# A change to a kernel

A Trainium2 kernel in raw Bass. Each change is traced through the code before it is run; then its result is given, and at the end why.

## The inputs

From the reference program:

~~~python
D_MODEL = 1024
BATCH = 1
SEQ = 128
DEPTH = 2
DEC_BATCH = 1
DEC_SEQ = 128
PAST_LEN = 128
GRID_W = 64
D_CONV = 512
N_HEADS = 8
HEAD_DIM = 64
V_DIM = 2 * HEAD_DIM
ATTN_W = N_HEADS * V_DIM
AXIS_DIM = HEAD_DIM // 2
ROPE_BASE = 10000.0
Q_BLOCK = 128
D_FF = 2816
N_EXPERTS = 8
TOP_K = 2
D_FF_EXPERT = 1408
N_DENSE = (DEPTH + 1) // 2
N_MOE = DEPTH // 2
ALPHA = (2 * DEPTH) ** 0.25
BETA = (8 * DEPTH) ** -0.25
LN_EPS = 1e-5
D_IN = 3 * D_CONV + 3 * ATTN_W + 2 * D_MODEL
IN_SPLITS = [D_CONV, 2 * D_CONV, 3 * D_CONV, 3 * D_CONV + ATTN_W, 3 * D_CONV + 2 * ATTN_W,
             3 * D_CONV + 3 * ATTN_W, 3 * D_CONV + 3 * ATTN_W + D_MODEL]
kernel_name = 'hybrid_diffusion_conv_diffattn_step'
_drawn_inputs = setup_inputs
def setup_inputs(seed: int = 0) -> dict:
    key = jax.random.key(seed)
    ks = iter(jax.random.split(key, 40))
    def nrm(shape, scale):
        return jax.random.normal(next(ks), shape, jnp.float32) * scale
    d = D_MODEL
    return {
        'x_prompt': nrm((BATCH, SEQ, d), 1.0),
        'x_sample': nrm((DEC_BATCH, DEC_SEQ, d), 1.0),
        'cache_k': nrm((DEC_BATCH, DEPTH, N_HEADS, PAST_LEN, V_DIM), 1.0),
        'cache_v': nrm((DEC_BATCH, DEPTH, N_HEADS, PAST_LEN, V_DIM), 1.0),
        'c': nrm((DEC_BATCH, d), 1.0),
        'c_ctx': nrm((d,), 1.0),
        'ln_in_g': 1.0 + nrm((d,), 0.02),
        'ln_in_b': nrm((d,), 0.02),
        'ada_w': nrm((DEPTH, d, 6 * d), 0.5 * d ** -0.5),
        'ada_b': nrm((DEPTH, 6 * d), 0.02),
        'w_in': nrm((DEPTH, d, D_IN), d ** -0.5),
        'conv_w': nrm((DEPTH, 3, D_CONV), 0.5),
        'conv_b': nrm((DEPTH, D_CONV), 0.02),
        'w_conv_out': nrm((DEPTH, D_CONV, d), D_CONV ** -0.5),
        'lam_q1': nrm((DEPTH, HEAD_DIM), 0.1),
        'lam_k1': nrm((DEPTH, HEAD_DIM), 0.1),
        'lam_q2': nrm((DEPTH, HEAD_DIM), 0.1),
        'lam_k2': nrm((DEPTH, HEAD_DIM), 0.1),
        'subln_g': 1.0 + nrm((DEPTH, V_DIM), 0.02),
        'w_attn_out': nrm((DEPTH, ATTN_W, d), ATTN_W ** -0.5),
        'w_out': nrm((DEPTH, d, d), BETA * d ** -0.5),
        'ln1_g': 1.0 + nrm((DEPTH, d), 0.02),
        'ln1_b': nrm((DEPTH, d), 0.02),
        'ln2_g': 1.0 + nrm((DEPTH, d), 0.02),
        'ln2_b': nrm((DEPTH, d), 0.02),
        'ffn_w_gate': nrm((N_DENSE, d, D_FF), d ** -0.5),
        'ffn_w_up': nrm((N_DENSE, d, D_FF), d ** -0.5),
        'ffn_w_down': nrm((N_DENSE, D_FF, d), BETA * D_FF ** -0.5),
        'moe_router': nrm((N_MOE, d, N_EXPERTS), d ** -0.5),
        'moe_w_gate': nrm((N_MOE, N_EXPERTS, d, D_FF_EXPERT), d ** -0.5),
        'moe_w_up': nrm((N_MOE, N_EXPERTS, d, D_FF_EXPERT), d ** -0.5),
        'moe_w_down': nrm((N_MOE, N_EXPERTS, D_FF_EXPERT, d), BETA * D_FF_EXPERT ** -0.5),
    }
def setup_inputs(seed=0):
    import zlib
    import numpy as np
    out = dict(_drawn_inputs(seed))
    spreads = {}
    factors = {'ln_in_b': 2.677,
     'conv_b': 31.312,
     'lam_q1': 7.013,
     'lam_k1': 8.0,
     'lam_q2': 6.765,
     'lam_k2': 8.0,
     'subln_g': 39.687,
     'ln_in_g': 2.774}
    for name, (base, spread) in spreads.items():
        noise = np.random.default_rng([zlib.crc32(name.encode()), seed]).standard_normal(out[name].shape)
        drawn = base * np.exp(spread * noise) if base else spread * noise
        out[name] = __import__('jax').numpy.asarray(drawn.astype(out[name].dtype))
    for name, factor in factors.items():
        out[name] = (out[name] * factor).astype(out[name].dtype)
    return out
~~~

## The kernel

This version passes the check below. Parts that the changes do not touch are left out, as marked.

~~~python
import math
from contextlib import ExitStack
import concourse.bass as bass
from concourse import mybir
F32 = mybir.dt.float32
F32R = mybir.dt.float32r
ALU = mybir.AluOpType
ACT = mybir.ActivationFunctionType
AX_X = mybir.AxisListType.X
P = 128
D = 1024
KD = D // P
T = 128
G = 2
DEPTH = 2
# ... lines 16 to 23 left out
DENSE_PARTS = 2816 // FF
COL = 512
D_IN = 6656
IN_BLOCKS = D_IN // COL
ADA_BLOCKS = 6 * D // COL
FCOL = FF // 4
ALPHA = (2 * DEPTH) ** 0.25
EPS = 1e-5
SCALE = HD ** -0.5
SLOTS = 3
PARTS = 4
# ... lines 35 to 40 left out
B_GB, B_GC, B_U, B_Q, B_K, B_V, B_GCONV, B_GATTN = 0, 1, 2, 3, 5, 7, 9, 11
V_CW, V_CB, V_SG, V_LAYER = 0, 12, 16, 17
V_LN = V_CW + V_LAYER * DEPTH
N_VEC = 5 * DEPTH + 8 + 1
def program(nc, a, out):
    with ExitStack() as ctx:
# ... lines 47 to 57 left out
        work = sb("work", [P, IN_BLOCKS, G * COL])
# ... lines 59 to 61 left out
        biasT = sb("biasT", [P, P])
        ident = sb("ident", [P, P])
        sel = sb("sel", [4, G, 2])
        ada_rows = sb("ada_rows", [4, SLOTS, COL])
        cond = sb("cond", [P, 2 * KD])
        cond_st = sb("cond_st", [P, KD, 66], F32R)
        adaT = sb("adaT", [P, DEPTH, 6, KD, G])
# ... lines 69 to 94 left out
        before = sb("before", [P, P])
# ... lines 96 to 106 left out
        bank = [ctx.enter_context(nc.psum_tensor(f"bank{i}", [P, COL], F32)) for i in range(8)]
# ... lines 108 to 126 left out
        def blk(b, g):
            return work[:, b, g * COL:(g + 1) * COL]
# ... lines 129 to 140 left out
        def head(b0, j):
            return work[:, b0 + j // 8, (j % 8) * VD:(j % 8 + 1) * VD]
# ... lines 143 to 146 left out
        ada_out = sem("ada_out")
        in_out0 = sem("in_out0")
        in_out1 = sem("in_out1")
# ... lines 150 to 157 left out
        ada_cols, ada_kept, coef_ok = sem("ada_cols"), sem("ada_kept"), sem("coef_ok")
        xhat_t, mod_act, mod_dve, mod_hi, mod_ok = (sem(n) for n in ("xhat_t", "mod_act", "mod_dve", "mod_hi", "mod_ok"))
        gcu_ok, conv_t, conv_f, conv_hi, conv_ok = (
            sem(n) for n in ("gcu_ok", "conv_t", "conv_f", "conv_hi", "conv_ok"))
# ... lines 162 to 175 left out
        Q_ADA = ADA_BLOCKS // SLOTS
        Q_PRE = (IN_BLOCKS + 5) // SLOTS
        Q_EXPERT = 12 // SLOTS
        turn0 = [DEPTH * Q_ADA, DEPTH * Q_ADA + Q_PRE + DENSE_PARTS * Q_EXPERT]
        FULL = (COL, 4)
        KINDS = [(FCOL, 4)] * 8 + [(COL, k1 - k0) for k0, k1 in DOWN]
        def cut(kind, unit):
            n, chunks = kind
# ... lines 184 to 189 stand in the diff
        def multiplied(eng, q, s, unit=PARTS - 1):
            eng.wait_ge(parts_free, q * (PARTS * SLOTS) + (PARTS * s + unit + 1 + PARTS))
        block = ctx.enter_context(nc.Block())
        @block.sync
        def _(sp):
            def load(q, s, half, shape, src):
                if not isinstance(q, int) or q > 0:
                    sp.wait_ge(lo_done, (q - 1) * (PARTS * SLOTS) + (PARTS * s + 2 * half + 2))
                n = shape[0] * shape[1]
                dst = raw[:, s, 2 * half * UNIT:2 * half * UNIT + n].rearrange("p (k n) -> p k n", n=shape[1])
                sp.dma_start(dst, src).then_inc(raw_in[s][half], 16)
            def columns(q, s, w, c0, n):
                for half in range(2):
                    load(q, s, half, (4, n), w[half * 4 * P:(half + 1) * 4 * P, :]
                         .rearrange("(k p) n -> p k n", p=P)[:, :, bass.ds(c0, n)])
            def rows(q, s, w, k0, k1):
                for half in range(2):
                    load(q, s, half, (k1 - k0, COL), w[k0 * P:k1 * P, half * COL:(half + 1) * COL]
                         .rearrange("(k p) n -> p k n", p=P))
            def expert(q, wg, wu, wd):
                for c in range(4):
                    columns(q + 2 * c // SLOTS, 2 * c % SLOTS, wg, c * FCOL, FCOL)
                    columns(q + (2 * c + 1) // SLOTS, (2 * c + 1) % SLOTS, wu, c * FCOL, FCOL)
                for d, (k0, k1) in enumerate(DOWN):
# ... lines 214 to 230 stand in the diff
                rows(q, 2, a["w_attn_out"][l], 0, 4)
                rows(q + 1, 0, a["w_attn_out"][l], 4, 8)
                rows(q + 1, 1, a["w_out"][l], 0, 4)
                rows(q + 1, 2, a["w_out"][l], 4, 8)
                q += 2
# ... lines 236 to 239 left out
                else:
                    def one(p, e):
                        expert(p * Q_EXPERT + q, *(a[n][0, bass.ds(e, 1)].rearrange("e d f -> (e d) f")
                                                   for n in ("moe_w_gate", "moe_w_up", "moe_w_down")))
                    with sp.Fori(0, NE - 1) as p:
                        one(p, p)
                    sp.wait_ge(plan_ok, 1)
                    last_pass = sp.value_load(plan[0:1, 0:1], min_val=NE - 1, max_val=PASSES - 1)
                    with sp.Fori(NE - 1, last_pass + 1) as p:
                        one(p, sp.value_load(plan[0:1, bass.ds(p - (NE - 2), 1)], min_val=0, max_val=NE - 1))
        @block.gpsimd
        def _(pool):
            n_self = [0]
            def then(ins):
                n_self[0] += 1
                ins.then_inc(pool_s, 1)
                pool.wait_ge(pool_s, n_self[0])
# ... lines 257 to 261 left out
            pool.sem_inc(ident_ok, 1)
            then(pool.memset(sel[:, :, :], 1.0))
            then(pool.affine_select(out=sel[:, 0, :], in_=sel[:, 0, :], compare_op=ALU.not_equal, fill=0.0,
                                    base=-2, pattern=[[0, 2]], channel_multiplier=1))
            then(pool.affine_select(out=sel[:, 0, :], in_=sel[:, 0, :], compare_op=ALU.not_equal, fill=0.0,
                                    base=-3, pattern=[[0, 2]], channel_multiplier=1))
            then(pool.affine_select(out=sel[:, 1, :], in_=sel[:, 1, :], compare_op=ALU.is_ge, fill=0.0,
                                    base=-2, pattern=[[0, 2]], channel_multiplier=1))
            then(pool.memset(eps_c[:, :], EPS))
            pool.sem_inc(const_ok, 1)
# ... lines 272 to 275 left out
            pool.dma_start(bias_rows[0:DEPTH * 6 * KD, :], a["ada_b"].rearrange("l (n p) -> (l n) p", p=P)).then_inc(ld_vec, 16)
            for l in range(DEPTH):
# ... lines 278 to 294 left out
            pool.sem_inc(const_ok, 1)
            pool.dma_start(rope[:, :, :], a["rope"]).then_inc(ld_small, 16)
            pool.dma_start(r_raw[:, :, :], a["moe_router"][0].rearrange("(k p) e -> p k e", p=P)).then_inc(ld_small, 16)
            def rests(q, s, kind=FULL):
                pool.wait_ge(lo_done, q * (PARTS * SLOTS) + PARTS * s)
                for unit in range(PARTS):
                    at, n = cut(kind, unit)
# ... lines 302 to 305 left out
            def load_ln(n):
                g, b = [(a["ln_in_g"], a["ln_in_b"]), (a["ln1_g"][0], a["ln1_b"][0]), (a["ln2_g"][0], a["ln2_b"][0]),
                        (a["ln1_g"][1], a["ln1_b"][1]), (a["ln2_g"][1], a["ln2_b"][1])][n]
                pool.dma_start(ln_gb[n][:, 0, :], g.unsqueeze(0).to_broadcast([P, D])).then_inc(ld_ln, 16)
                pool.dma_start(ln_gb[n][:, 1, :], b.unsqueeze(0).to_broadcast([P, D])).then_inc(ld_ln, 16)
            def make_x(n):
# ... lines 312 to 316 left out
                pool.sem_inc(x_ok, 1)
            load_ln(0)
            for l in range(DEPTH):
                if l:
                    pool.wait_ge(lam_dot, l)
                for i, name in enumerate(("lam_q1", "lam_k1", "lam_q2", "lam_k2")):
                    pool.dma_start(lamv[:, i, :], a[name][l].unsqueeze(0).to_broadcast([P, HD])).then_inc(ld_lam, 16)
# ... lines 324 to 328 left out
                pool.wait_ge(in_out0, SLOTS + IN_BLOCKS * l + RUNS_QKV * SLOTS)
                for i, (b0, o) in enumerate(((B_K, out[2]), (B_V, out[3]))):
                    for half in range(2):
                        pool.dma_start(o[0, l, 4 * half:4 * half + 4].rearrange("h t d -> t h d"),
                                       blk(b0 + half, 0).rearrange("p (h d) -> p h d", h=4)).then_inc(kv_kept, 16)
# ... lines 334 to 343 left out
            for g in range(G):
                pool.wait_ge(x_ok, 2 * DEPTH + g + 1)
                pool.dma_start(out[g][0], x[:, g, :]).then_inc(stored, 16)
            pool.wait_ge(stored, 16 * G)
            pool.wait_ge(kv_kept, 64 * DEPTH)
        @block.scalar
        def _(act):
            act_n = [0]
            def then(ins):
                act_n[0] += 1
                ins.then_inc(act_s, 1)
                act.wait_ge(act_s, act_n[0])
            def hi(q, s, units=range(PARTS), kind=FULL):
                for unit in units:
                    at, n = cut(kind, unit)
# ... lines 359 to 362 left out
                    nc.scalar.activation(w_hi[:, unit, 0:n], raw[:, s, at:at + n], ACT.Copy).then_inc(hi_done, 1)
            def ln_std(n):
                for g in range(G):
                    act.wait_ge(stats_ok, G * n + g + 1)
                    nc.scalar.activation(sd[:, g:g + 1], mv[:, g, 1:2], ACT.Sqrt, bias=eps_c[:, 0:1]).then_inc(std_ok, 1)
            def modulate(n):
                for g in range(G):
                    act.wait_ge(xhat_t, G * n + g + 1)
                    for k in range(4):
                        ins = nc.scalar.activation(modulated[:, g, k, :], bank[2 * g][:, k * T:(k + 1) * T], ACT.Identity,
                                                   bias=modB[:, n, k, g:g + 1], scale=modA[:, n, k, g:g + 1])
# ... lines 374 to 376 left out
                    nc.scalar.activation(xT_hi[:, :, g, :], modulated[:, g, :, :], ACT.Copy).then_inc(mod_hi, 1)
# ... lines 378 to 404 left out
            def gathered(p):
                for i in range(2):
                    act.wait_ge(gx_mm, p + 1)
                    nc.scalar.activation(xT_hi[:, 4 * i:4 * i + 4, 0, :], four(bank[2 * i]), ACT.Copy).then_inc(gx_hi, 1)
            def one_pass(q, p, last):
                kinds = KINDS + [KINDS[0]]
                for j in range(12):
# ... lines 412 to 415 left out
                    if j in (2, 4, 6, 9):
# ... lines 417 to 419 left out
                        nc.scalar.activation(hT_hi[:, k0:k1, 0, :], t_bank(c)[:, 0:(k1 - k0) * T].rearrange("p (k t) -> p k t", t=T),
                                             ACT.Copy).then_inc(hT_hi_ok, 1)
                    if j == 1:
                        act.wait_ge(st_t, p + 1)
                        nc.scalar.activation(selT, bank[3][:, 0:G * T].rearrange("p (g t) -> p g t", g=G), ACT.Copy)\
# ... lines 425 to 427 left out
                    if j == 11:
                        multiplied(act, q + 3, 2, 1)
                        nc.scalar.activation(y_hi[:, 0:4], four(bank[1]), ACT.Copy).then_inc(y_hi_ok, 1)
                    if ahead:
                        hi(nq, ns, (2, 3), kinds[j + 1])
                    if j == 11:
                        multiplied(act, q + 3, 2)
                        nc.scalar.activation(y_hi[:, 4:8], four(bank[3]), ACT.Copy).then_inc(y_hi_ok, 1)
# ... lines 436 to 439 left out
            act.sem_inc(in_out0, SLOTS)
            act.sem_inc(ada_out, SLOTS)
            act.wait_ge(c_zero, 1)
            act.dma_start(c_rows[0:KD, :], a["c_ctx"].rearrange("(n p) -> n p", p=P)).then_inc(ld_c, 16)
            act.dma_start(c_rows[KD:2 * KD, :], a["c"][0].rearrange("(n p) -> n p", p=P)).then_inc(ld_c, 16)
            act.wait_ge(c_t, 1)
            nc.scalar.activation(cond[:, :], bank[7][:, 0:2 * KD], ACT.Silu).then_inc(silu_ok, 1)
            act.wait_ge(silu_ok, 1)
            act.wait_ge(cond_hi, 1)
            for g in range(G):
                nc.scalar.activation(cond_st[:, :, 2 * g:2 * g + 1], cond[:, g * KD:(g + 1) * KD].unsqueeze(2), ACT.Copy)\
                    .then_inc(cond_hi, 1)
            def ada_turn(q):
                for s in range(SLOTS):
                    hi(q + (s + 1) // SLOTS, (s + 1) % SLOTS)
                    multiplied(act, q, s)
                    nc.scalar.activation(ada_rows[:, s, :], bank[4 + s][0:4, :], ACT.Copy).then_inc(ada_out, 1)
            hi(0, 0)
# ... lines 458 to 492 stand in the diff
                conv_parts((0, 1, 2, 3))
                q0 += 1
                hi(q0, 1)
                gate(q0, 0, IN_BLOCKS - 1)
# ... lines 497 to 499 left out
                for step in range(JOBS + 4):
                    j = step
                    if j < JOBS:
# ... lines 503 to 506 left out
                        nc.scalar.activation(qkT[:, j % 2, 0:n], bank[2 + j % 2][:, 0:n], ACT.Copy).then_inc(j_qkT, 1)
                    j = step - 1
                    if 0 <= j < JOBS:
# ... lines 510 to 513 left out
                        for i in range(2):
                            ins = nc.scalar.activation(e_buf[:, j % 2, i, 0:n], s_bank(j, i)[:, 0:n], ACT.Exp,
                                                       bias=nmx[:, j % 2, i:i + 1], scale=SCALE,
# ... lines 517 to 519 left out
                    if 0 <= j < JOBS:
# ... lines 521 to 523 left out
                        nc.scalar.activation(cv[:, 0, :], head(B_Q, j), ACT.Square, accum_out=osq[:, j:j + 1]).then_inc(j_sq, 1)
                act.wait_ge(j_sq, JOBS * (l + 1))
                nc.scalar.activation(osd[:, :], osq[:, :], ACT.Sqrt, bias=eps_c[:, 0:1], scale=1.0 / VD).then_inc(osd_ok, 1)
                for i in range(4):
                    act.wait_ge(oT_t, 4 * l + i + 1)
                    nc.scalar.activation(hT_hi[:, 4 * (i // 2):4 * (i // 2) + 4, i % 2, :], four(bank[i]), ACT.Copy,
# ... lines 530 to 534 left out
                for i in range(4):
                    act.wait_ge(m_t, 4 * l + i + 1)
                    nc.scalar.activation(xT_hi[:, 4 * (i // 2):4 * (i // 2) + 4, i % 2, :], four(bank[i]), ACT.Copy)\
# ... lines 538 to 565 left out
        def _(dve):
            dve_n = [0]
            V = nc.vector
            def then(ins):
                dve_n[0] += 1
                ins.then_inc(dve_s, 1)
                dve.wait_ge(dve_s, dve_n[0])
            def lo(q, s, units=range(PARTS), kind=FULL):
                for unit in units:
                    at, n = cut(kind, unit)
                    dve.wait_ge(hi_done, q * (PARTS * SLOTS) + (PARTS * s + unit + 1))
                    at += unit // 2 * 2 * UNIT
                    V.tensor_tensor(w_lo[:, unit, 0:n], raw[:, s, at:at + n], w_hi[:, unit, 0:n].bitcast(F32),
                                    ALU.subtract).then_inc(lo_done, 1)
# ... lines 580 to 589 left out
            def rests_by_pool(q, s):
                dve.wait_ge(lo_done, q * (PARTS * SLOTS) + (PARTS * s + PARTS))
# ... lines 592 to 606 left out
            def residual_norm(n, first_half, second_half):
# ... lines 608 to 615 left out
                def add(g):
# ... lines 617 to 660 left out
            def route():
# ... lines 662 to 668 left out
                dve.sem_inc(r_max, 1)
# ... lines 670 to 673 left out
                for i, best in ((0, 3), (1, 4)):
# ... lines 675 to 679 left out
                    if i == 1:
                        then(V.tensor_tensor(one_hot[:, :, :], E(4), E(5), ALU.add))
                        dve.sem_inc(mask_ok, 1)
# ... lines 683 to 697 left out
            def make_plan():
# ... lines 699 to 718 left out
                dve.sem_inc(plan_ok, 1)
            def selection(p):
                at = bass.ds(p, 1)
# ... lines 722 to 730 left out
            def one_pass(q, p, last):
                kinds = KINDS + [KINDS[0]]
                for j in range(12):
                    nq, ns = q + (j + 1) // SLOTS, (j + 1) % SLOTS
                    ahead = j < 11 or not last
                    if ahead:
                        lo(nq, ns, (0, 1), kinds[j + 1])
# ... lines 738 to 753 left out
                    if ahead:
                        lo(nq, ns, (2, 3), kinds[j + 1])
# ... lines 756 to 766 left out
            def rotate(b):
                v = blk(b, 1).rearrange("p (m c h i) -> p m c h i", c=2, h=2, i=16)
                x1, x2 = v[:, :, :, 0, :], v[:, :, :, 1, :]
                t4 = [rope_t[:, i * 256:(i + 1) * 256].rearrange("p (m c i) -> p m c i", c=2, i=16) for i in range(4)]
                cos = rope[:, 0, :].rearrange("p (c i) -> p c i", c=2).unsqueeze(1).to_broadcast([P, 8, 2, 16])
                sin = rope[:, 1, :].rearrange("p (c i) -> p c i", c=2).unsqueeze(1).to_broadcast([P, 8, 2, 16])
# ... lines 773 to 777 left out
                then(V.tensor_tensor(x2, t4[2], t4[3], ALU.add))
            dve.sem_inc(in_out1, SLOTS)
            V.memset(c_rows, 0.0).then_inc(c_zero, 1)
            V.memset(cond_st[:, :, :].bitcast(F32), 0.0).then_inc(cond_hi, 1)
            V.memset(r_hi[:, :, :].bitcast(F32), 0.0)
            V.memset(r_lo[:, :, :].bitcast(F32), 0.0).then_inc(r_zero, 1)
            dve.wait_ge(cond_hi, 1 + G)
            for g in range(G):
# ... lines 786 to 816 stand in the diff
                ln_b = vecT[:, ln + KD:ln + 2 * KD].unsqueeze(2).to_broadcast([P, KD, G])
                V.scalar_tensor_tensor(out=modA[:, n], in0=adaT[:, l, 3 * i + 1], scalar=1.0, in1=ln_g, op0=ALU.add, op1=ALU.mult)
# ... lines 819 to 835 stand in the diff
                    dve.wait_ge(r_parts, 1)
                    V.tensor_tensor(r_lo[:, :, 0:NE], r_raw[:, :, :], r_hi[:, :, 0:NE].bitcast(F32), ALU.subtract).then_inc(r_parts, 1)
                dve.wait_ge(ld_lam, 64 * (l + 1))
                for i in range(2):
                    ins = V.tensor_tensor_reduce(out=lamv[:, 2 * i, :], in0=lamv[:, 2 * i, :], in1=lamv[:, 2 * i + 1, :], scale=1.0,
                                                 scalar=0.0, op0=ALU.mult, op1=ALU.add, accum_out=lams[:, i:i + 1])
# ... lines 842 to 852 stand in the diff
                    bias = vecT[:, V_CB + V_LAYER * l + c:V_CB + V_LAYER * l + c + 1]
                    t = bank[6 + c % 2][:, :].rearrange("p (w g t) -> p w g t", w=2, g=G)
                    then(V.tensor_copy(pad[:, :, 1:T + 1], t[:, 1]))
                    then(V.tensor_scalar(cv[:, :, :], pad[:, :, 0:T], w[0], bias, ALU.mult, ALU.add))
                    then(V.scalar_tensor_tensor(out=cv[:, :, :], in0=pad[:, :, 1:T + 1], scalar=w[1], in1=cv[:, :, :],
                                                op0=ALU.mult, op1=ALU.add))
                    then(V.scalar_tensor_tensor(out=cv[:, :, :], in0=pad[:, :, 2:T + 2], scalar=w[2], in1=cv[:, :, :],
# ... lines 860 to 880 stand in the diff
                for c in range(KC):
                    conv(c)
                    if c == 1:
                        lo(q0, 0)
                for c in range(KC):
                    dve.wait_ge(conv_hi, KC * l + c + 1)
# ... lines 887 to 892 stand in the diff
                    multiplied(dve, q0, 1, 2 * half + 1)
                    for g in range(G):
                        ins = V.tensor_tensor(blk(B_GCONV + half, g), bank[4 + 2 * g + half][:, :], blk(B_GCONV + half, g), ALU.mult)
                    ins.then_inc(conv_out, 1)
                dve.wait_ge(lam_exp, l + 1)
                then(V.tensor_tensor(lams[:, 4:5], lams[:, 3:4], lams[:, 2:3], ALU.subtract))
                then(V.tensor_scalar(lams[:, 4:5], lams[:, 4:5], -lam_init(l), None, ALU.add))
                for step in range(JOBS + 4):
# ... lines 901 to 909 left out
                    if 0 <= j < JOBS:
# ... lines 911 to 916 left out
                        V.scalar_tensor_tensor(out=p_buf[:, y, 0:n], in0=e_buf[:, y, 1, 0:n], scalar=rsum[:, y, 1:2],
                                               in1=p_buf[:, y, 0:n], op0=ALU.mult, op1=ALU.add).then_inc(j_p, 1)
# ... lines 919 to 924 left out
                    if 0 <= j < JOBS:
                        dve.wait_ge(j_o, JOBS * l + j + 1)
                        V.tensor_copy(head(B_Q, j), bank[4 + j % 2][:, 2 * T:2 * T + VD]).then_inc(j_oc, 1)
# ... lines 928 to 930 left out
                for half in range(2):
                    o = work[:, B_Q + half, :].rearrange("p (j d) -> p j d", j=8)
                    V.tensor_tensor(o, o, ors[:, 8 * half:8 * half + 8].unsqueeze(2).to_broadcast([P, 8, VD]), ALU.mult)\
                        .then_inc(on_ok, 1)
                for i in range(4):
                    dve.wait_ge(oT_hi, 4 * l + i + 1)
                    at = (slice(None), slice(4 * (i // 2), 4 * (i // 2) + 4), i % 2, slice(None))
                    V.scalar_tensor_tensor(out=hT_lo[at], in0=four(bank[i]), scalar=sublng[:, l:l + 1],
                                           in1=hT_hi[at].bitcast(F32), op0=ALU.mult, op1=ALU.subtract).then_inc(oT_ok, 1)
                rests_by_pool(q0, 2)
                lo(q0 + 1, 0)
# ... lines 942 to 948 left out
                for i in range(4):
                    dve.wait_ge(m_hi, 4 * l + i + 1)
                    at = (slice(None), slice(4 * (i // 2), 4 * (i // 2) + 4), i % 2, slice(None))
                    V.tensor_tensor(xT_lo[at], four(bank[i]), xT_hi[at].bitcast(F32), ALU.subtract).then_inc(m_ok, 1)
# ... lines 953 to 976 left out
            dve.wait_ge(ld_ln, 32 * (2 * DEPTH + 1))
            for g in range(G):
                dve.wait_ge(xhat_ok, G * 2 * DEPTH + g + 1)
                then(V.tensor_tensor(x[:, g, :], xhat[:, g, :], ln_gb[2 * DEPTH][:, 0, :], ALU.mult))
                V.tensor_tensor(x[:, g, :], x[:, g, :], ln_gb[2 * DEPTH][:, 1, :], ALU.add).then_inc(x_ok, 1)
        @block.tensor
        def _(pe):
# ... lines 984 to 1003 left out
            def columns(q, s, units, outs, n):
                for unit in units:
                    unit_ready(q, s, unit)
                    for k in range(2):
                        kk = 2 * unit + k
                        for g, o in enumerate(outs):
                            ins = mm3(o, xT_hi[:, kk, g, :], xT_lo[:, kk, g, :], part(w_hi, unit, k, n),
                                      part(w_lo, unit, k, n), kk == 0, kk == KD - 1)
                    ins.then_inc(parts_free, 1)
            def rows(q, s, outs, lhs_hi, lhs_lo, k0, k1, start, stop):
                first = cut((1, k1 - k0), 0)[1]
# ... lines 1015 to 1041 left out
            def expert(q, ec, start, stop, norm):
# ... lines 1043 to 1050 left out
                for j in range(8):
                    jq, js, c = q + j // SLOTS, j % SLOTS, j // 2
                    if j % 2 == 0:
                        if c:
                            pe.wait_ge(g_silu, ec * 4 + c)
                        outs = [bank[g][:, 0:FCOL] for g in range(G)]
# ... lines 1057 to 1063 left out
                    else:
                        if c:
                            pe.wait_ge(hT_ok, ec * 4 + c)
                        outs = [bank[2 + g][:, 0:FCOL] for g in range(G)]
# ... lines 1068 to 1082 left out
            def scatter(p, last):
                pe.wait_ge(st_ok, p + 1)
                pe.wait_ge(y_ok, p * 2 + 2)
                for half in range(2):
                    for g in range(G):
                        at = slice(4 * half, 4 * half + 4)
# ... lines 1089 to 1092 left out
            def one_pass(q, p, first, last):
                hc = (p + DENSE_PARTS) * 4
                for j in range(8):
                    jq, js, c = q + j // SLOTS, j % SLOTS, j // 2
                    if j % 2 == 0:
# ... lines 1098 to 1101 left out
                        columns(jq, js, (0, 1), [bank[0][:, 0:FCOL]], FCOL)
                        if c:
                            transpose_h(c - 1, hc, p)
                        columns(jq, js, (2, 3), [bank[0][:, 0:FCOL]], FCOL)
                        if c == 0 and not first:
                            scatter(p - 1, False)
                    else:
                        columns(jq, js, (0, 1), [bank[2][:, 0:FCOL]], FCOL)
# ... lines 1110 to 1116 left out
                        columns(jq, js, (2, 3), [bank[2][:, 0:FCOL]], FCOL)
# ... lines 1118 to 1136 left out
                ins.then_inc(hT_t, 1)
            ACC = [bank[4:6], bank[6:8]]
            pe.sem_inc(parts_free, PARTS)
            pe.wait_ge(ident_ok, 1)
            pe.wait_ge(ld_c, 32)
# ... lines 1142 to 1155 stand in the diff
                            kk = 2 * unit + k
                            for w in (w_hi, w_lo):
# ... lines 1158 to 1186 stand in the diff
                        columns(q, s, range(PARTS), outs, COL)
                def conv_transposes(chunks):
                    for c in chunks:
                        if c >= 2:
                            pe.wait_ge(conv_f, KC * l + c - 1)
                        for i, b in enumerate((B_GB, B_GC)):
                            for g in range(G):
# ... lines 1194 to 1212 stand in the diff
                row_block(q0, 1, ACC, hT_hi, hT_lo, 0, 4, True, True)
                pe.wait_ge(roped, l + 1)
                pe.wait_ge(ld_cache, 32 * (l + 1))
                pe.wait_ge(in_out0, SLOTS + IN_BLOCKS * (l + 1))
                pe.wait_ge(in_out1, SLOTS + IN_BLOCKS * (l + 1))
                for step in range(JOBS + 4):
# ... lines 1219 to 1221 left out
                    if j < JOBS:
# ... lines 1223 to 1225 left out
                        pe.transpose(o[:, 0:T], head(B_Q, j), ident[:, :])
# ... lines 1227 to 1231 left out
                    if 0 <= j < JOBS:
# ... lines 1233 to 1236 left out
                        for i in range(2):
                            r = slice(HD * i, HD * (i + 1))
# ... lines 1239 to 1332 left out
_OUTS = [(1, T, D), (1, T, D), (1, DEPTH, HEADS, T, VD), (1, DEPTH, HEADS, T, VD)]
# ... lines 1334 to 1341 left out
def kernel(**inputs):
# ... lines 1343 to 1351 left out
    outs = [nc.dram_tensor(f"out_{i}", s, F32, kind="ExternalOutput").ap() for i, s in enumerate(_OUTS)]
# ... lines 1353 to 1355 left out
~~~

## The check

Each version is built for the chip and then run in the instruction-level simulator with its race detector on. The run must end, and the outputs must be finite and agree with the reference within bounds. A version can fail by a data race, a semaphore race, a deadlock, NaN or inf, wrong values, a read of memory that it has not written, or a refusal by the build. The simulator fills memory that was never written with NaN and refuses most reads of bytes that still belong to an earlier tile.

## Change 1, to the kernel above

~~~diff
--- before.py
+++ after.py
@@ -184,6 +184,13 @@
             first = 2 if chunks > 2 else 1
             return (0, first * n) if unit % 2 == 0 else (first * n, (chunks - first) * n)
         RUNS_IN = IN_BLOCKS // SLOTS
+        assert RUNS_IN == Q_ADA
+        def in_turn(l, t):
+            return t * 2 + (Q_ADA + 1) if l == 0 else t + turn0[1]
+        def in_bank(l, s):
+            return 2 * s if l else (0, 2, 0)[s]
+        def in_wait(l, s, j):
+            return j if l else j + (2, 0, 1)[s]
         RUNS_QKV = (B_GCONV - B_Q) // SLOTS
         def t_bank(c):
             return bank[(1, 3, 1, 2)[c]]
@@ -214,17 +221,22 @@
                     rows(q + (8 + d) // SLOTS, (8 + d) % SLOTS, wd, k0, k1)
             for s in range(SLOTS):
                 columns(0, s, a["ada_w"][0], s * COL, COL)
-            for l in range(DEPTH):
-                with sp.Fori(int(l == 0), Q_ADA) as i:
-                    for s in range(SLOTS):
-                        columns(i + Q_ADA * l, s, a["ada_w"][l], i * (SLOTS * COL) + s * COL, COL)
+            def ada_turn(q, l, t):
+                for s in range(SLOTS):
+                    columns(q, s, a["ada_w"][l], t * (SLOTS * COL) + s * COL, COL)
+            with sp.Fori(1, Q_ADA) as i:
+                ada_turn(i, 0, i)
             for l in range(DEPTH):
                 with sp.Fori(0, RUNS_QKV) as i:
+                    if l == 0:
+                        ada_turn(i * 2 + Q_ADA, 1, i)
                     for s in range(SLOTS):
-                        columns(i + turn0[l], s, a["w_in"][l], i * (SLOTS * COL) + (B_Q + s) * COL, COL)
-                for turn, b in ((RUNS_QKV, B_GB), (RUNS_QKV + 1, B_GCONV)):
+                        columns(in_turn(l, i), s, a["w_in"][l], i * (SLOTS * COL) + (B_Q + s) * COL, COL)
+                for t, b in ((RUNS_QKV, B_GB), (RUNS_QKV + 1, B_GCONV)):
+                    if l == 0:
+                        ada_turn(in_turn(0, t) - 1, 1, t)
                     for s in range(SLOTS):
-                        columns(turn0[l] + turn, s, a["w_in"][l], (b + s) * COL, COL)
+                        columns(in_turn(l, t), s, a["w_in"][l], (b + s) * COL, COL)
                 q = turn0[l] + RUNS_IN
                 columns(q, 0, a["w_in"][l], (IN_BLOCKS - 1) * COL, COL)
                 rows(q, 1, a["w_conv_out"][l], 0, 4)
@@ -458,35 +470,40 @@
             ada_turn(0)
             act.wait_ge(const_ok, 1)
             ln_std(0)
-            with act.Fori(1, DEPTH * Q_ADA) as i:
+            with act.Fori(1, Q_ADA) as i:
                 ada_turn(i)
             act.wait_ge(ld_small, 32)
             act.wait_ge(r_zero, 1)
             nc.scalar.activation(r_hi[:, :, 0:NE], r_raw[:, :, :], ACT.Copy).then_inc(r_parts, 1)
             for l in range(DEPTH):
-                q0 = turn0[l]
                 act.wait_ge(coef_ok, l + 1)
                 modulate(2 * l)
                 act.wait_ge(x_ok, 2 * l + 1)
                 def copied(q, s, b):
                     hi(q + (s + 1) // SLOTS, (s + 1) % SLOTS)
                     multiplied(act, q, s)
-                    nc.scalar.activation(work[:, b, 0:COL], bank[2 * s][:, :].unsqueeze(1), ACT.Copy).then_inc(in_out0, 1)
+                    nc.scalar.activation(work[:, b, 0:COL], bank[in_bank(l, s)][:, :].unsqueeze(1), ACT.Copy).then_inc(in_out0, 1)
                 def gate(q, s, b):
                     multiplied(act, q, s)
                     for g, kept in enumerate((in_out0, in_out1)):
-                        nc.scalar.activation(blk(b, g), bank[2 * s + g][:, :], ACT.Sigmoid).then_inc(kept, 1)
+                        nc.scalar.activation(blk(b, g), bank[in_bank(l, s) + g][:, :], ACT.Sigmoid).then_inc(kept, 1)
                 with act.Fori(0, RUNS_QKV) as i:
+                    if l == 0:
+                        ada_turn(i * 2 + Q_ADA)
                     for s in range(SLOTS):
-                        copied(i + q0, s, bass.ds(i * SLOTS + (B_Q + s), 1))
-                q0 += RUNS_QKV
+                        copied(in_turn(l, i), s, bass.ds(i * SLOTS + (B_Q + s), 1))
+                q0 = in_turn(l, RUNS_QKV)
+                if l == 0:
+                    ada_turn(q0 - 1)
                 for s in range(SLOTS):
                     copied(q0, s, slice(B_GB + s, B_GB + s + 1))
-                q0 += 1
                 def conv_parts(chunks):
                     for c in chunks:
                         act.wait_ge(conv_f, KC * l + c + 1)
                         nc.scalar.activation(hT_hi[:, c, :, :], conv_res(c), ACT.Copy).then_inc(conv_hi, 1)
+                q0 = in_turn(l, RUNS_QKV + 1)
+                if l == 0:
+                    ada_turn(q0 - 1)
                 for s in range(SLOTS):
                     hi(q0 + (s + 1) // SLOTS, (s + 1) % SLOTS)
                     gate(q0, s, B_GCONV + s)
@@ -786,31 +803,35 @@
                 V.tensor_tensor(cond_st[:, :, 2 * g + 1:2 * g + 2], cond[:, g * KD:(g + 1) * KD].unsqueeze(2),
                                 cond_st[:, :, 2 * g:2 * g + 1].bitcast(F32), ALU.subtract).then_inc(cond_ok, 1)
             ada_blocks = adaT[:, :, :, :, :].rearrange("p l v (h k) g -> p (l v h) (k g)", h=2)
-            def keep_columns(b, count, s):
-                dve.wait_ge(ada_cols, count)
-                V.tensor_copy(ada_blocks[:, b, :], bank[s][:, 0:4 * G].unsqueeze(1)).then_inc(ada_kept, 1)
-            def ada_turn(q, first):
+            def keep_columns(b, s):
+                dve.wait_ge(ada_cols, b + (s + 1))
+                at = slice(b + s, b + s + 1) if isinstance(b, int) else bass.ds(b + s, 1)
+                V.tensor_copy(ada_blocks[:, at, :], bank[7][:, 0:4 * G].unsqueeze(1)).then_inc(ada_kept, 1)
+            def ada_turn(q, b):
                 for s in range(SLOTS):
-                    lo(q + (s + 1) // SLOTS, (s + 1) % SLOTS)
-                    if first and s == 2:
-                        keep_columns(slice(0, 1), 1, 0)
-                    if not first:
-                        keep_columns(bass.ds(q * SLOTS + (s - 2), 1), q * SLOTS + (s - 1), (s + 1) % SLOTS)
+                    lo(q + (s + 1) // SLOTS, (s + 1) % SLOTS, (0, 1))
+                    if s == 2:
+                        keep_columns(b, 0)
+                    lo(q + (s + 1) // SLOTS, (s + 1) % SLOTS, (2, 3))
+                keep_columns(b, 1)
+            dve.sem_inc(ada_kept, 1)
             lo(0, 0)
-            ada_turn(0, True)
+            ada_turn(0, 0)
+            keep_columns(0, 2)
             dve.wait_ge(ld_x, 32)
             layer_norm(0)
-            with dve.Fori(1, DEPTH * Q_ADA) as i:
-                ada_turn(i, False)
+            with dve.Fori(1, Q_ADA) as i:
+                ada_turn(i, i * SLOTS)
+                keep_columns(i * SLOTS, 2)
             dve.wait_ge(vec_t, 1)
             V.tensor_copy(vecT[:, :], bank[3][:, 0:P]).then_inc(vec_ok, 1)
             V.tensor_copy(biasT[:, :], bank[3][:, P:2 * P]).then_inc(vec_ok, 1)
-            for b in (DEPTH * ADA_BLOCKS - 2, DEPTH * ADA_BLOCKS - 1):
-                keep_columns(slice(b, b + 1), b + 1, b % SLOTS)
-            dve.wait_ge(ada_kept, DEPTH * ADA_BLOCKS)
             dve.wait_ge(vec_ok, 2)
-            by_chunk = adaT[:, :, :, :, :].rearrange("p l v k g -> p (l v k) g")
-            then(V.tensor_tensor(by_chunk, by_chunk, biasT[:, 0:DEPTH * 6 * KD].unsqueeze(2).to_broadcast([P, DEPTH * 6 * KD, G]), ALU.add))
+            def add_bias(l):
+                dve.wait_ge(ada_kept, ADA_BLOCKS * (l + 1) + 1)
+                by_chunk = adaT[:, l].rearrange("p v k g -> p (v k) g")
+                bias = biasT[:, l * 6 * KD:(l + 1) * 6 * KD].unsqueeze(2).to_broadcast([P, 6 * KD, G])
+                then(V.tensor_tensor(by_chunk, by_chunk, bias, ALU.add))
             def coefficients(n):
                 l, i, ln = n // 2, n % 2, V_LN + n * 2 * KD
                 ln_g = vecT[:, ln:ln + KD].unsqueeze(2).to_broadcast([P, KD, G])
@@ -819,17 +840,15 @@
                 then(V.scalar_tensor_tensor(out=modB[:, n], in0=adaT[:, l, 3 * i + 1], scalar=1.0, in1=ln_b, op0=ALU.add,
                                             op1=ALU.mult))
                 then(V.tensor_tensor(modB[:, n], modB[:, n], adaT[:, l, 3 * i], ALU.add))
+            add_bias(0)
             coefficients(0)
             dve.sem_inc(coef_ok, 1)
             for l in range(DEPTH):
-                q0 = turn0[l]
                 if l == 0:
                     for g in range(G):
                         modulate(0, g)
                         modulated_rests(0, g)
-                    for n in range(1, 2 * DEPTH):
-                        coefficients(n)
-                    dve.sem_inc(coef_ok, 1)
+                    coefficients(1)
                     for i in range(DEPTH):
                         then(V.tensor_scalar(sublng[:, i:i + 1], vecT[:, V_SG + V_LAYER * i:V_SG + V_LAYER * i + 1],
                                              1.0 - lam_init(i), None, ALU.mult))
@@ -842,11 +861,11 @@
                 ins.then_inc(lam_dot, 1)
                 dve.wait_ge(x_ok, 2 * l + 1)
                 if l:
-                    rests_by_pool(q0, 0)
+                    rests_by_pool(turn0[l], 0)
                 def copied(q, s, b):
                     lo(q + (s + 1) // SLOTS, (s + 1) % SLOTS)
                     multiplied(dve, q, s)
-                    V.tensor_copy(work[:, b, COL:2 * COL], bank[2 * s + 1][:, :].unsqueeze(1)).then_inc(in_out1, 1)
+                    V.tensor_copy(work[:, b, COL:2 * COL], bank[in_bank(l, s) + 1][:, :].unsqueeze(1)).then_inc(in_out1, 1)
                 def conv(c):
                     dve.wait_ge(conv_t, KC * l + c + 1)
                     w = [vecT[:, V_CW + V_LAYER * l + 4 * i + c:V_CW + V_LAYER * l + 4 * i + c + 1] for i in range(3)]
@@ -860,21 +879,33 @@
                                                 op0=ALU.mult, op1=ALU.add))
                     V.tensor_tensor(conv_res(c), t[:, 0], cv[:, :, :], ALU.mult).then_inc(conv_f, 1)
                 with dve.Fori(0, RUNS_QKV) as i:
+                    if l == 0:
+                        ada_turn(i * 2 + Q_ADA, i * SLOTS + ADA_BLOCKS)
                     for s in range(SLOTS):
-                        copied(i + q0, s, bass.ds(i * SLOTS + (B_Q + s), 1))
-                q0 += RUNS_QKV
+                        copied(in_turn(l, i), s, bass.ds(i * SLOTS + (B_Q + s), 1))
+                        if l == 0 and s == 0:
+                            keep_columns(i * SLOTS + ADA_BLOCKS, 2)
+                q0 = in_turn(l, RUNS_QKV)
+                if l == 0:
+                    ada_turn(q0 - 1, ADA_BLOCKS + RUNS_QKV * SLOTS)
                 dve.wait_ge(ld_small, 32)
                 dve.wait_ge(in_out1, SLOTS + IN_BLOCKS * l + RUNS_QKV * SLOTS)
                 for s in range(SLOTS):
                     copied(q0, s, slice(B_GB + s, B_GB + s + 1))
+                    if l == 0 and s == 0:
+                        keep_columns(ADA_BLOCKS + RUNS_QKV * SLOTS, 2)
                     rotate((B_Q, B_Q + 1, B_K)[s])
-                q0 += 1
+                q0 = in_turn(l, RUNS_QKV + 1)
+                if l == 0:
+                    ada_turn(q0 - 1, ADA_BLOCKS + RUNS_QKV * SLOTS + SLOTS)
                 lo(q0, 1)
                 dve.wait_ge(in_out0, SLOTS + IN_BLOCKS * l + B_GCONV)
                 dve.wait_ge(in_out1, SLOTS + IN_BLOCKS * l + B_GCONV)
                 then(V.tensor_tensor(work[:, B_GC, :], work[:, B_GC, :], work[:, B_U, :], ALU.mult))
                 dve.sem_inc(gcu_ok, 1)
                 lo(q0, 2)
+                if l == 0:
+                    keep_columns(ADA_BLOCKS + RUNS_QKV * SLOTS + SLOTS, 2)
                 rotate(B_K + 1)
                 dve.sem_inc(roped, 1)
                 q0 += 1
@@ -887,6 +918,11 @@
                     V.tensor_tensor(hT_lo[:, c, :, :], conv_res(c), hT_hi[:, c, :, :].bitcast(F32), ALU.subtract)\
                         .then_inc(conv_ok, 1)
                 lo(q0, 1)
+                if l == 0:
+                    add_bias(1)
+                    coefficients(2)
+                    coefficients(3)
+                    dve.sem_inc(coef_ok, 1)
                 dve.wait_ge(in_out0, SLOTS + IN_BLOCKS * (l + 1))
                 dve.wait_ge(in_out1, SLOTS + IN_BLOCKS * (l + 1))
                 for half in range(2):
@@ -1142,14 +1178,16 @@
             pe.transpose(bank[7][:, 0:P], c_rows, ident[:, :]).then_inc(c_t, 1)
             pe.wait_ge(cond_ok, G)
             pe.wait_ge(const_ok, 1)
-            def turn_columns(s):
+            def turn_columns(b, s):
+                pe.wait_ge(ada_out, b + (s + 1 + SLOTS))
+                pe.wait_ge(ada_kept, b + (s + 1))
                 for c in range(4):
-                    ins = pe.matmul(bank[s][:, c * G:(c + 1) * G], ada_rows[:, s, c * P:(c + 1) * P], sel[:, :, 0],
+                    ins = pe.matmul(bank[7][:, c * G:(c + 1) * G], ada_rows[:, s, c * P:(c + 1) * P], sel[:, :, 0],
                                     start=True, stop=True)
                 ins.then_inc(ada_cols, 1)
-            def ada_turn(q, first):
+            def ada_turn(q, b):
                 for s in range(SLOTS):
-                    pe.wait_ge(ada_out, q * SLOTS + (s + 1))
+                    pe.wait_ge(ada_out, b + (s + 1))
                     for unit in range(PARTS):
                         unit_ready(q, s, unit)
                         for k in range(2):
@@ -1158,29 +1196,21 @@
                                 ins = pe.matmul(bank[4 + s][0:66, :], cond_st[:, kk, :], part(w, unit, k, COL),
                                                 start=kk == 0 and w is w_hi, stop=kk == KD - 1 and w is w_lo)
                         ins.then_inc(parts_free, 1)
-                    if not first or s:
-                        pe.wait_ge(ada_out, q * SLOTS + (s + SLOTS))
-                        if not first:
-                            pe.wait_ge(ada_kept, q * SLOTS + (s - 3))
-                        turn_columns((s - 1) % SLOTS)
-            ada_turn(0, True)
-            with pe.Fori(1, DEPTH * Q_ADA) as i:
-                ada_turn(i, False)
+                    if s:
+                        turn_columns(b, s - 1)
+            with pe.Fori(0, Q_ADA) as i:
+                ada_turn(i, i * SLOTS)
+                turn_columns(i * SLOTS, 2)
             pe.wait_ge(ld_vec, 16 * N_VEC)
             pe.transpose(bank[3][:, 0:P], vec_rows, ident[:, :])
             pe.transpose(bank[3][:, P:2 * P], bias_rows, ident[:, :]).then_inc(vec_t, 1)
-            pe.wait_ge(ada_out, DEPTH * ADA_BLOCKS + SLOTS)
-            pe.wait_ge(ada_kept, DEPTH * ADA_BLOCKS - SLOTS)
-            turn_columns(SLOTS - 1)
-            pe.wait_ge(ada_kept, DEPTH * ADA_BLOCKS)
             pe.wait_ge(vec_ok, 2)
             for l in range(DEPTH):
-                q0 = turn0[l]
                 transpose_xhat(2 * l)
                 def in_block(q, s, j, first=False):
-                    pe.wait_ge(in_out0, j)
-                    pe.wait_ge(in_out1, j)
-                    outs = [bank[2 * s][:, :], bank[2 * s + 1][:, :]]
+                    pe.wait_ge(in_out0, in_wait(l, s, j))
+                    pe.wait_ge(in_out1, in_wait(l, s, j))
+                    outs = [bank[in_bank(l, s) + g][:, :] for g in range(G)]
                     if first:
                         first_block(q, outs, COL, 2 * l)
                     else:
@@ -1194,19 +1224,32 @@
                                 ins = pe.transpose(bank[6 + c % 2][:, (2 * i + g) * T:(2 * i + g + 1) * T],
                                                    work[:, b, g * COL + c * P:g * COL + (c + 1) * P], ident[:, :])
                         ins.then_inc(conv_t, 1)
+                if l == 0:
+                    ada_turn(Q_ADA, ADA_BLOCKS)
                 for s in range(SLOTS):
-                    in_block(q0, s, IN_BLOCKS * l + s + 1, s == 0)
+                    in_block(in_turn(l, 0), s, IN_BLOCKS * l + s + 1, s == 0)
+                    if l == 0 and s == 0:
+                        turn_columns(ADA_BLOCKS, 2)
                 with pe.Fori(1, RUNS_QKV) as i:
+                    if l == 0:
+                        ada_turn(i * 2 + Q_ADA, i * SLOTS + ADA_BLOCKS)
                     for s in range(SLOTS):
-                        in_block(i + q0, s, i * SLOTS + (IN_BLOCKS * l + s + 1))
+                        in_block(in_turn(l, i), s, i * SLOTS + (IN_BLOCKS * l + s + 1))
+                        if l == 0 and s == 0:
+                            turn_columns(i * SLOTS + ADA_BLOCKS, 2)
                 for pos in range(RUNS_QKV * SLOTS, IN_BLOCKS):
-                    in_block(q0 + pos // SLOTS, pos % SLOTS, IN_BLOCKS * l + pos + 1)
+                    t, s = pos // SLOTS, pos % SLOTS
+                    if l == 0 and s == 0 and t < RUNS_IN:
+                        ada_turn(in_turn(0, t) - 1, ADA_BLOCKS + t * SLOTS)
+                    in_block(in_turn(l, t) if t < RUNS_IN else turn0[l] + t, s, IN_BLOCKS * l + pos + 1)
+                    if l == 0 and s == 0 and t < RUNS_IN:
+                        turn_columns(ADA_BLOCKS + t * SLOTS, 2)
                     if pos == IN_BLOCKS - 3:
                         pe.wait_ge(gcu_ok, l + 1)
                         conv_transposes((0, 1))
                     if pos == IN_BLOCKS - 2:
                         conv_transposes((2, 3))
-                q0 += RUNS_IN
+                q0 = turn0[l] + RUNS_IN
                 pe.wait_ge(in_out0, SLOTS + IN_BLOCKS * (l + 1) - 1)
                 pe.wait_ge(in_out1, SLOTS + IN_BLOCKS * (l + 1) - 1)
                 pe.wait_ge(conv_ok, KC * (l + 1))
~~~

### Trace

1. The hunks, in order.
 - Helpers: `in_turn`, `in_bank`, `in_wait` give layer 0 a new turn numbering, input banks (0,2,0) and waits.
 - SP: the layer-1 `ada_w` loads move from one leading loop to turns interleaved with the layer-0 `w_in` loads.
 - ACT: the leading ada loop stops at Q_ADA. `ada_turn` is inserted before each layer-0 input turn, and evictions read `bank[in_bank(l, s)]`.
 - DVE: `keep_columns` now always reads bank 7. `ada_kept` gets an initial increment, and the bias add is split per layer. Coefficients 2 and 3 move behind the layer-0 convolution.
 - DVE input part: ada turns are interleaved, with the third keep placed after `copied` s=0, or after `lo(q0, 2)` in the last turn.
 - PE: `turn_columns(b, s)` writes bank 7 under waits on `ada_out` and `ada_kept`. Ada turns and late `turn_columns(..., 2)` are interleaved with `in_block`.

2. Constants. ADA_BLOCKS = 12, Q_ADA = 4, IN_BLOCKS = 13, RUNS_IN = 4, RUNS_QKV = (9-3)//3 = 2, Q_PRE = 6, DENSE_PARTS = 2, so turn0 = [8, 22]. `assert RUNS_IN == Q_ADA` holds. `in_turn(0, t)` gives 5, 7, 9, 11 and the layer-1 ada turns are 4, 6, 8, 10. The following turn is turn0[0]+4 = 12. Turns 0 to 12 are gapless on SP, ACT, DVE and PE; layer 1 gives 22 to 25, as before.

3. Do the layer-0 input bank waits cover reuse? Block pos, once evicted, brings `in_out0` to 3+pos+1.
 - s=0 reuses bank 0 after pos-1 and needs pos+3 = j+2. The table gives 2.
 - s=1 reuses bank 2 after pos-3 and needs j. The table gives 0.
 - s=2 reuses bank 0 after pos-2 and needs j+1. The table gives 1.
 - Pos 0 waits for 3, the initial value; pos 2 waits for 4; pos 12 waits for 15, meaning pos 11 is out.
 `in_out1` is raised by DVE for pos 0 to 8 and by ACT from pos 9. The wait of 12 at pos 9 precedes the matmuls that ACT's first gate needs, so the two sources do not mix.

4. Bank 7 in the leading turns. `dve.sem_inc(ada_kept, 1)` makes the count 1. `turn_columns(0, 0)` waits for `ada_out` 4 and `ada_kept` 1. `turn_columns(0, 1)` waits for kept 2, after the keep of block 0. Block n always waits for kept n+1, which means block n-1 has been read. The first write also follows the ACT Silu that reads bank 7: `cond_ok` depends on `cond`. At i=3 the last keep gives 13, and `add_bias(0)` waits for 13. These counts agree.

5. Does an interleaved turn deadlock? For turn 4, b=12, PE runs s=0, then s=1, `turn_columns(12, 0)` (`ada_out` 16 = 3+13, kept 13), then s=2, `turn_columns(12, 1)` (17, kept 14), `in_block(5, 0)`, and `turn_columns(12, 2)` (18, kept 15). DVE runs `lo` (4,1), (4,2), (5,0) units 0 and 1, keep 12, (5,0) units 2 and 3, keep 13, `lo` (5,1), the copy, then keep 14. Units 0 and 1 of (5,0) need only the (4,2) matmuls, which PE issues after `turn_columns(12, 0)` and without waiting for keep 12. Keep 14 needs only `in_block(5, 0)` to have passed. There is no cycle. The middle turn 6 (b=15) is the same with values shifted by 3.

6. Are `ada_rows` and banks 4 to 6 protected? ACT overwrites `ada_rows[:, s]` after `multiplied` of the next turn. Those matmuls come after the `turn_columns` reads on PE, where matmuls complete in program order. Bank 4+s waits `ada_out >= b+s+1`: for b=12, s=0 that is 13 = 3+10, so block 9 is out. That closes it.

7. The last interleaved turn, 10/11 (b = 12+6+3 = 21). Who uses banks 6 and 7 next? `conv_transposes((0, 1))` runs after `in_block` at pos 10 and writes `bank[6 + c % 2]`: c=0 in bank 6, c=1 in bank 7. For bank 6, `turn_columns(21, 2)` has waited for `ada_out` 27 = 3+24, so ACT's read of block 23 is finished. Bank 6 is safe.

8. Bank 7 at the same point. PE order: `in_block(11, 0)`, `turn_columns(21, 2)` into bank 7 (waits kept 24, meaning block 22), `in_block(11, 1)`, `pe.wait_ge(gcu_ok, l + 1)`, four transposes to bank 6, four to bank 7. The read of block 23 is `keep_columns(21, 2)`, raising `ada_kept` to 25. Is there a PE wait for 25 before c=1? DVE order is `lo(q0, 1)`, the GC*U multiply, `dve.sem_inc(gcu_ok, 1)`, `lo(q0, 2)`, and only then that keep. So `gcu_ok` is raised before the read.

9. Could another wait close it?
 - `in_block(11, 1)` needs the low parts of (11,1), made by `lo(q0, 1)`, also before the keep; its `in_out` waits are 11.
 - In `conv_transposes`, only `c >= 2` waits, on `conv_f`.
 - The next PE step needing `lo(q0, 2)` is pos 11, after the transposes.
 - The body of `unit_ready` is left out, but the (11,1) matmuls cannot depend on the keep: `multiplied` and the staging of (11,2) in the single set of `w_hi` units are fed by those matmuls.
 The only printed wait for 25 is DVE's own, in `add_bias(1)`. DVE's read and PE's write of bank 7 are unordered.

10. Timing also favours the clash. `lo(11, 2)` unit 3 needs ACT's `hi` for that unit, which follows the PE matmuls of (11,1) unit 3. PE goes directly on to eight transposes, while DVE still has that subtraction ahead of the keep. The Trainium skill's PSUM page says that a TensorE write and a VectorE access to one bank and quadrant need a semaphore between them. The bytes overlap too: columns 0 to 7 of bank 7 are read, and the first c=1 transpose writes columns 0 to 127.

11. Remaining places. `coef_ok` reaches 2 after `coefficients(3)`, before layer 1 needs it. `coefficients(1)` reads only layer 0 of `adaT`, complete after `add_bias(0)`. In earlier turns bank 7's next writer is always another `turn_columns` with its kept wait, so only turn 11 is exposed.

12. Weighing. Turn numbers, input bank waits and the column handshake agree, and no cycle shows. One fault remains: the convolution transpose into bank 7 is not ordered after DVE's keep of ada block 23. It exists on every schedule, so the race detector is expected to report it before wrong layer-1 modulation values could be compared. The forecast is a data race on PSUM bank 7.

Verdict before the run: it fails with a data race (chance of passing: 6 in 100).

### Result

The version failed with a data race.

~~~text
PsumBankConflict: PSUM bank conflict (core 0): DVE READ(bank7) and the earlier PE WRITE(bank7) both use PSUM bank 7, partitions 0-31, and nothing orders them: the earlier instruction is PE instruction #1035 and engine DVE is only synchronized with PE instructions through #1027.
Prior Instruction I-7031 :  PE Matmult out=[dt.float32@bank7_set+384:[[512, 128], [1, 128]]] in=[dt.float32@ident_set:[[128, 128], [1, 128]], dt.float32@work_set+1664:[[13312, 128], [1, 128]]] start_tensor_calc=True stop_tensor_calc=True is_transpose=True tile_size=(128, 128) tile_position=(0, 0)  update:S[conv_t]++1
Current Instruction I-3826 : DVE TensorCopy wait:S[ada_cols]>=24 out=[dt.float32@adaT_set+184:[[192, 128], [1, 8]]] in=[dt.float32@bank7_set:[[512, 128], [1, 8]]]  update:S[ada_kept]++1
~~~

## Trying a fix

Steps 8 and 9 found this. PE #1035 is the `conv_t` transpose into bank 7; DVE's `TensorCopy`, waiting for `ada_cols` 24, is `keep_columns(..., 2)` for block 23, synchronized only through #1027. PE can wait for `ada_kept` 25; moving the keep alone to right before `dve.sem_inc(gcu_ok, 1)`, behind the GC*U multiply, would not attest its completion.

~~~diff
--- before.py
+++ after.py
@@ -1247,4 +1247,5 @@
                     if pos == IN_BLOCKS - 3:
                         pe.wait_ge(gcu_ok, l + 1)
+                        pe.wait_ge(ada_kept, DEPTH * ADA_BLOCKS + 1)
                         conv_transposes((0, 1))
                     if pos == IN_BLOCKS - 2:
~~~

The initial 1 plus 24 keeps gives exactly 25, so the wait orders the last bank 7 read before both transposes. The new risk is a cycle: the keep follows `lo(q0, 2)`, which needs turn 11's s=1 matmuls, but PE issues those and `turn_columns` for block 23 before the wait. In layer 1 the count already stands. A later fault hidden by the early stop, perhaps around the delayed coefficients, remains the main doubt. Chance of passing: 88 in 100.

The patched version passed the check.

The run confirms that the wait on `ada_kept` closes the reported pair without a deadlock, and the check found no later fault; the patched version was not run on a chip. It cures the fault. Placed before c=0, it also holds back the bank 6 transposes, an overlap that a wait between c=0 and c=1 would keep. That moving the keep "would not attest its completion" was not tested.

## Why change 1 failed

The deciding rule is on the Trainium skill's PSUM page: a PE write and a DVE read of one bank and quadrant must be ordered. A chip is exposed too (not run): columns 0 to 7 can be overwritten before they are read, or the accesses can collide.

The kernel before the change kept columns from `bank[s]`, s at most 2, and PE waited for `ada_kept` at `DEPTH * ADA_BLOCKS` before any input block.

The trace in hindsight. The forecast before the run was right. Steps 8 and 9 decided it, and the counts of 24, 25 and 27 hold. Step 9 left the body of `unit_ready` open and step 10 leaned on ACT's unprinted waits; the message settles the missing order. Step 5 says that keep 14 needs only `in_block(5, 0)`; it also waits for `ada_cols` 15, which `turn_columns(12, 2)` raises after that block, and this closes no cycle. The value 2 for DENSE_PARTS in step 2 rests on FF, which is not printed, and does not affect the finding. The patched version passed, which supports the absence of a deadlock claimed in step 5 and the single fault named in step 12.

To carry over. When a change moves a scratch PSUM result into a bank that a later phase also writes, find the last reader of that bank and check that the next phase's first writer is ordered after that read, directly or through other waits. A semaphore that the reading engine raises before the read does not order it.
